# A change to a kernel

A Trainium2 kernel in Tile. Each change is traced through the code before it is run; then its result is given, and at the end why.

## The inputs

From the reference program:

~~~python
D_MODEL = 2048
BATCH = 1
SEQ = 256
DEPTH = 1
HEAD_DIM = 128
DIL_GROUPS = ((128, 1), (512, 4), (2048, 16))
HEADS_PER_DIL_GROUP = 4
N_HEADS_A = HEADS_PER_DIL_GROUP * len(DIL_GROUPS)
N_HEADS_B = 4
WIDTH_A = N_HEADS_A * HEAD_DIM
WIDTH_B = N_HEADS_B * HEAD_DIM
A_OUT = HEADS_PER_DIL_GROUP * HEAD_DIM
D_IN = 3 * WIDTH_A + 3 * WIDTH_B + 2 * D_MODEL
D_FF = 5632
CONV_WIDTH = 3
PLE_DIM = 256
BLOCK = 128
RMS_EPS = 1e-6
ALIBI_MAX = 8.0
N_Q_HEADS = 16
N_KV_HEADS = 2
HEAD_DIM_2 = 64
Q_PER_KV = N_Q_HEADS // N_KV_HEADS
WINDOW = 128
ATTN_WIDTH = N_Q_HEADS * HEAD_DIM_2
KV_WIDTH = N_KV_HEADS * HEAD_DIM_2
SSM_GROUP = 16
SSM_GROUPS = 32
SSM_WIDTH = SSM_GROUP * SSM_GROUPS
SSM_STATE = 64
DT_MIN = 0.001
DT_MAX = 0.1
IN_COLS = ATTN_WIDTH + 2 * KV_WIDTH + SSM_WIDTH + 2 * D_MODEL
NEG_BIG = -1e30
_drawn_inputs = setup_inputs
def setup_inputs(seed=0):
    out = dict(first_inputs(seed))
    for name, value in second_inputs(seed + 1).items():
        if name != "x":
            out[name + "_2"] = value
    return out
def setup_inputs(seed=0):
    import zlib
    import numpy as np
    out = dict(_drawn_inputs(seed))
    spreads = {}
    factors = {'conv_b': 6.741,
     'attn_norm_g_2': 8.0,
     'b_in_2': 8.0,
     'attn_sinks_2': 8.0,
     'ssm_a_re_2': 64.0,
     'ssm_a_im_2': 64.0,
     'ssm_log_dt_2': 64.0,
     'ssm_b_re_2': 64.0,
     'ssm_b_im_2': 64.0,
     'ssm_c_re_2': 64.0,
     'ssm_c_im_2': 64.0,
     'b_glu_2': 8.0,
     'ffn_norm_g_2': 5.733,
     'conv_b_2': 8.0,
     'final_norm_g_2': 7.775}
    for name, (base, spread) in spreads.items():
        noise = np.random.default_rng([zlib.crc32(name.encode()), seed]).standard_normal(out[name].shape)
        drawn = base * np.exp(spread * noise) if base else spread * noise
        out[name] = __import__('jax').numpy.asarray(drawn.astype(out[name].dtype))
    for name, factor in factors.items():
        out[name] = (out[name] * factor).astype(out[name].dtype)
    return out
~~~

## The kernel

This version passes the check below. Parts that the changes do not touch are left out, as marked.

~~~python
import math
from collections import deque
from contextlib import ExitStack
import numpy as np
import concourse.bass as bass
import concourse.tile as tile
from concourse import mybir
F32 = mybir.dt.float32
F32R = mybir.dt.float32r
BF16 = mybir.dt.bfloat16
I32 = mybir.dt.int32
AF = mybir.ActivationFunctionType
OP = mybir.AluOpType
AX = mybir.AxisListType
PSUM = bass.MemoryType.PSUM
D = 2048
DFF = 5632
EPS = 1e-6
BIG = 3e32
NB = DFF // 512
RAW_BUFS = 3
HL_BUFS = 4
LEAD = 3
T4_BUFS = 27
SLOW_BUDGET = 1.7
DEBT = 4.0
WARM = (4, 2, 3)
FIRST_SIZES = [1, 1, 2, 2, 2]
X_PIECES = {0: [0], 2: [1], 3: [2], 4: [3], 5: [4, 5], 6: [6, 7]}
BG_AT_ONCE = 2
def shape_constants():
    i = np.arange(128)
    d = (i[:, None] - i[None, :]).astype(np.float64)
    blocks = []
    for dil in (1, 4, 16):
        diag = np.where((d >= 0) & (d % dil == 0), d, BIG)
        off = d + 128
        off = np.where((off % dil == 0) & ((off <= 128) if dil == 1 else True), off, BIG)
        blocks += [off, diag]
    tri = (i[:, None] >= i[None, :]).astype(np.float64)
    ones = np.ones((128, 128))
    before = np.where(i[:, None] < i[None, :], 0.0, -1e30)
    neg = np.concatenate([before, np.zeros((128, 128)), before], 1)
    diag2 = np.where(d >= 0, d, BIG)
    off2 = np.where(d < 0, d + 128, BIG)
    par = np.zeros((128, 128))
    par[:, 0] = (i // 16) % 2 == 0
    par[:, 1] = (i // 16) % 2 == 1
    return np.concatenate(blocks + [tri, ones, neg, off2, diag2, np.eye(128), par], 1).astype(np.float32)
C_DIST, C_TRI, C_ONES, C_NEG, C_D2, C_ID, C_PAR = 0, 768, 896, 1024, 1408, 1664, 1792
SLOPES_1 = np.exp2(-8.0 * np.arange(1, 13, dtype=np.float32) / np.float32(12)).astype(np.float32)
SLOPES_2 = np.exp2(-8.0 * np.arange(1, 17, dtype=np.float32) / np.float32(16)).astype(np.float32)
def operand(x):
    return x[:, 0], x[:, 1], x
class Unit:
    def __init__(self, chunks, n, evac, pre=None, turned=False, mid=None, tail=0):
        self.mid, self.tail, self.kept = mid, tail, []
        self.chunks, self.n, self.evac, self.pre, self.turned = chunks, n, evac, pre, turned
        self.kh = 1024 // n if turned else 2
        self.banks = n // 128 if turned else 2
    def matmuls(self, nc, ps, ops, hi, lo, first, end, left):
        nk, n = len(ops), self.n
        if left < self.tail:
            self.kept.append((ops, hi, lo, first, end))
            for t in range(2 if end else 0):
                for x in self.kept:
                    self.products(nc, ps, *x, [(k, t) for k in range(len(x[0]))])
                if t == 0:
                    self.mid(ps)
            return
        order = [(k, t) for k in range(nk) for t in range(self.banks)]
        if end:
            order.sort(key=lambda kt: kt[1])
        half = len(order) // 2
        self.products(nc, ps, ops, hi, lo, first, end, order[:half])
        if self.mid and end:
            self.mid(ps)
        self.products(nc, ps, ops, hi, lo, first, end, order[half:])
    def products(self, nc, ps, ops, hi, lo, first, end, order):
        nk, n = len(ops), self.n
        for k, t in order:
            xh, xl, both = ops[k]
            s = slice(t * 128, t * 128 + 128)
            start, stop = first and k == 0, end and k == nk - 1
            if self.turned:
                nc.tensor.matmul(ps[t], hi[:, k, s], both, start=start, stop=False)
                nc.tensor.matmul(ps[t][:, 0:256], lo[:, k, s], xh, start=False, stop=stop)
            else:
                o = ps[t][:, :n]
                nc.tensor.matmul(o, xl[:, s], hi[:, k, :n], start=start, stop=False)
                nc.tensor.matmul(o, xh[:, s], hi[:, k, :n], start=False, stop=False)
                nc.tensor.matmul(o, xh[:, s], lo[:, k, :n], start=False, stop=stop)
class Prog:
    def __init__(self, tc, ctx, ins, out, tap=None):
        self.tc, self.nc, self.ins, self.out = tc, tc.nc, ins, out
        self.tap = tap or (lambda *a: None)
        pool = lambda name, bufs=1, **k: ctx.enter_context(tc.tile_pool(name=name, bufs=bufs, **k))
        self.p_raw = pool("raw", RAW_BUFS)
        self.p_hl = pool("hl", HL_BUFS)
        self.p_t4 = pool("t4", T4_BUFS)
        self.p_b16 = pool("b16", 2)
        self.p_row = pool("row", 2)
        self.p_sm = pool("sm", 4)
        self.p_c = pool("const", 1)
        self.p_acc = pool("acc", 4, space=PSUM)
        self.p_tp = pool("tp", 2, space=PSUM)
        self.p_ms = pool("ms", 2, space=PSUM)
        self.items = []
        self.fg = deque()
        self.bg = deque()
        self.slow = deque()
        self.born = {}
        self.hs = 0
        self.budget = SLOW_BUDGET
# ... lines 115 to 118 left out
    def name(self, s):
        self.n += 1
        return f"{s}_{self.n}"
    def t4(self, shape, dt=F32, name="t"):
        return self.p_t4.tile(shape, dt, name=self.name(name), tag="t4")
    def b16(self, shape, name="b"):
        return self.p_b16.tile(shape, F32, name=self.name(name), tag="b16")
    def sm(self, shape, name="s", dt=F32, bufs=4):
        return self.p_sm.tile(shape, dt, name=self.name(name), tag=f"sm{name}", bufs=bufs)
    def const(self, shape, name, dt=F32):
        return self.p_c.tile(shape, dt, name=name)
    def tp(self, shape):
        return self.p_tp.tile(shape, F32, name=self.name("tp"), tag="tp")
    def ms(self, shape):
        return self.p_ms.tile(shape, F32, name=self.name("ms"), tag="ms")
    def advance(self, q):
        while q:
            try:
                next(q[0])
                return
            except StopIteration:
                q.popleft()
    def job(self, gen):
        self.fg.append(gen)
        self.born[gen] = self.hs
    def charge(self, cost):
        self.budget -= cost
    def stage(self, q, job):
        try:
            self.charge(next(job) or 0)
        except StopIteration:
            q.remove(job)
    def step(self, moved):
        for _ in range(2 if len(self.fg) > 2 else 1):
            if not moved and self.fg and self.born[self.fg[0]] < self.hs:
                self.stage(self.fg, self.fg[0])
        for job in list(self.bg)[:self.at_once]:
            self.stage(self.bg, job)
        while self.slow and self.budget > 0:
            try:
                cost = next(self.slow[0])
            except StopIteration:
                self.slow.popleft()
                continue
            if not cost:
                break
            self.budget -= cost
        self.budget = min(SLOW_BUDGET, max(self.budget, -DEBT) + SLOW_BUDGET)
    def need(self, key):
        while key not in self.XT:
            if self.fg:
                self.advance(self.fg)
            else:
                assert self.bg or self.slow, f"nothing makes {key}"
                self.advance(self.bg or self.slow)
        return self.XT[key]
    def ahead(self, keys):
        moved = False
        for k in keys[self.hs:self.hs + 2]:
            if any(x not in self.XT for x in k):
                self.advance(self.fg)
                moved = True
        return moved
    def wait(self, *keys):
        while any(k not in self.XT for k in keys):
            yield
    def drain(self, q):
        while q:
            self.advance(q)
    def unit(self, w, k0, nk, n0, n, xt, evac, pre=None, sizes=None, turned=False, mid=None, tail=0):
        chunks, c = [], 0
        sizes = list(sizes or [])
        while c < nk:
            m = sizes.pop(0) if sizes else min(2048 // n if turned else 4, nk - c)
            chunks.append((w, k0 + c * 128, m, n0, n, [(xt, c + a) if isinstance(xt, str) else xt[c + a] for a in range(m)]))
            c += m
        self.items.append(Unit(chunks, n, evac, pre, turned, mid, tail))
    def call(self, fn):
        self.items.append(fn)
    def run(self, setup):
# ... lines 199 to 205 left out
        def dma(upto):
            while st["dma"] < min(upto, len(chunks)):
                i = st["dma"]
                w, k0, m, n0, n, _ = chunks[i][2]
                if i in self.pre_dma:
                    self.pre_dma[i]()
                kc = 2 * chunks[i][0].kh
                shape = [128, kc, 2048 // kc]
                raw = self.p_raw.tile(shape, F32, name=f"raw{i}", tag="raw")
                nc.sync.dma_start(raw[:, :m, :n], w[k0:k0 + m * 128, n0:n0 + n].rearrange("(k p) n -> p k n", p=128))
                raws[i] = raw
                st["dma"] += 1
        def split(upto):
            while st["half"] < min(upto, len(halves)):
# ... lines 220 to 224 left out
                hi = self.p_hl.tile([128, kh, 1024 // kh], F32R, name=f"hi{s}", tag="hi")
                lo = self.p_hl.tile([128, kh, 1024 // kh], F32R, name=f"lo{s}", tag="lo")
                raw = raws[ci][:, h:h + e, :n]
                nc.scalar.activation(hi[:, :e, :n], raw, AF.Copy)
                nc.vector.tensor_tensor(lo[:, :e, :n], raw, hi[:, :e, :n].bitcast(F32), op=OP.subtract)
                his[s], los[s] = hi, lo
                st["half"] += 1
                if h + kh >= m:
                    del raws[ci]
        dma(RAW_BUFS)
        for u in self.items:
            if not isinstance(u, Unit):
                u()
                continue
            if u.pre:
                u.pre()
            ps = None
            for i, c in enumerate(u.chunks):
                _, _, m, _, n, xt = c
                for h in range(0, m, u.kh):
                    ops = [self.need(x) for x in xt[h:h + u.kh]]
                    split(self.hs + 1)
                    if ps is None:
                        ps = [self.p_acc.tile([128, 512], F32, name=self.name("acc"), tag="acc")
                              for _ in range(u.banks)]
                    hi, lo = his.pop(self.hs), los.pop(self.hs)
                    end = i == len(u.chunks) - 1 and h + u.kh >= m
                    left = sum(-(-x[2] // u.kh) for x in u.chunks[i:]) - h // u.kh - 1
                    u.matmuls(nc, ps, ops, hi, lo, i == 0 and h == 0, end, left)
                    nxt = self.hs + min(LEAD, self.hs + 1) + 1
                    split(nxt)
                    dma((halves[nxt][0] if nxt < len(halves) else len(chunks)) + RAW_BUFS)
                    self.hs += 1
                    if end:
# ... lines 259 to 263 left out
    def transpose(self, out, in_):
        n = in_.shape[0]
        self.nc.tensor.transpose(out, in_, self.ident[:n, :n])
    def cols(self, specs, ahead=2, wait=3):
        nc = self.nc
        pend = deque()
        for spec in list(specs) + [None] * ahead:
            if spec is not None:
                rows, dst = spec
                r = self.p_row.tile([128, 128], F32, name=self.name("rows"), tag="rows", bufs=3)
# ... lines 274 to 276 left out
                pend.append((r, dst))
            if len(pend) > ahead or (spec is None and pend):
                r, dst = pend.popleft()
                n = dst.shape[1]
# ... lines 281 to 285 left out
    def row_bcast(self, vec):
        r = self.p_row.tile([128, 512], F32, name=self.name("gb"), tag="gb")
        n = vec.shape[-1]
        self.nc.gpsimd.dma_start(r[:, :n], bass.AP(tensor=vec.tensor, offset=vec.offset, ap=[[0, 128], [1, n]]))
        return r
    def split_to(self, dst, src):
        hi, lo = dst
        self.nc.scalar.activation(hi, src, AF.Copy)
        self.nc.vector.tensor_tensor(lo, src, hi.bitcast(F32), op=OP.subtract)
    def xt_job(self, name, kt0, X, gain=None, nk=4):
        nc = self.nc
        for a0 in range(0, nk, 2):
# ... lines 298 to 305 left out
            else:
                for a in range(m):
                    k = kt0 + a0 + a
                    nc.scalar.activation(xt[:, a, 0], ps[:, a], AF.Copy, scale=gain[:, k:k + 1])
                for a in range(m):
                    k = kt0 + a0 + a
# ... lines 312 to 316 left out
    def rstd_begin(self, ss):
        v = self.sm([128, 2], "v")
        self.nc.vector.tensor_reduce(v, ss[:, :, 0:3], axis=AX.X, op=OP.add)
        self.nc.vector.tensor_scalar(v, v, 0.5 / D, 0.5 * EPS, op0=OP.mult, op1=OP.add)
        return v
    def rstd(self, ss, v, name, urgent=True, cols=(0, 1)):
        nc = self.nc
# ... lines 324 to 332 left out
        for it in range(3):
# ... lines 334 to 345 left out
            y = y2
        return out
    def square(self, ss, t, j, x):
        junk = self.p_row.tile([128, 512], BF16, name=self.name("junk"), tag="junk", bufs=1)
        self.nc.scalar.activation(junk[:, :x.shape[-1]], x, AF.Square, accum_out=ss[:, t, j:j + 1])
    def rows(self, r):
        p = self.tp([128, 2, 128])
        for t in range(2):
            self.transpose(p[:, t], r[:, t:t + 1].to_broadcast([128, 128]))
        o = self.p_row.tile([128, 2, 128], F32, name=self.name("R"), tag="gb")
        self.nc.scalar.activation(o, p, AF.Copy)
        return o.rearrange("p t n -> p (t n)")[:, None, :].to_broadcast([128, 2, 256])
    def sum_parts(self, o, ps):
        for a in range(2):
            self.nc.scalar.activation(o[:, a], ps[a][:, 256:512], AF.Copy)
        for a in range(2):
            self.nc.vector.tensor_tensor(o[:, a], o[:, a], ps[a][:, 0:256], op=OP.add)
    def evac_scaled(self, ps, rstd, name):
        o = self.t4([128, 2, 512], name=name)
        for t in range(2):
            self.nc.scalar.activation(o[:, t, :], ps[t], AF.Copy, scale=rstd[:, t:t + 1])
        return o
def first_block(P):
    nc, I = P.nc, P.ins
    w_in = I["w_in"][0]
    S = {}
    C = I["shape_consts"]
    tok = lambda ap: ap.rearrange("(t p) n -> p t n", p=128)
    def setup():
# ... lines 375 to 377 left out
        P.ident = P.const([128, 128], "ident")
        nc.sync.dma_start(P.ident, C[:, C_ID:C_ID + 128])
        def warm_up(n):
            p = P.ms([128, 512])
            for _ in range(n):
                nc.tensor.matmul(p, warm[:, 0, :128], warm[:, 1], start=True, stop=True)
# ... lines 384 to 386 left out
        P.g_mix = P.const([128, 16], "g_mix")
        r = P.p_row.tile([128, 128], F32, name=P.name("rows"), tag="rows", bufs=3)
# ... lines 389 to 394 left out
        def before_first():
            P.advance(P.fg)
            warm_up(WARM[2])
        P.items.insert(0, before_first)
    def load_x(dst, n0, n):
        nc.sync.dma_start(dst[:, :, n0:n0 + n], tok(I["x"][0])[:, :, n0:n0 + n])
    def x_piece(i):
        for j in X_PIECES[i]:
            load_x(S["x"], 256 * j, 256)
    P.pre_dma = {i: (lambda i=i: x_piece(i)) for i in X_PIECES}
# ... lines 405 to 422 left out
    def columns():
        rows = lambda ap: ap.rearrange("o (r c) -> (o r) c", c=128)
        P.g_ffn = P.const([128, 16], "g_ffn")
        P.cw1 = P.const([128, 4, 88], "cw1")
        cw = I["conv_w"][0].rearrange("w (r c) -> w r c", c=128)
        specs = [(rows(I["g_ffn_pre"]), P.g_ffn)] + [(cw[w], P.cw1[:, w]) for w in range(3)]
        specs.append((rows(I["conv_b"]), P.cw1[:, 3]))
        yield from P.cols(specs + second_columns(P))
        nc.vector.tensor_scalar(P.bq, P.bq, 0.125, None, op0=OP.mult)
    def alloc_heads(key, how):
        def go():
            S[key] = how()
        return go
    def rows(q):
        if ("R", q) not in S:
            S["R", q] = P.rows(P.need("rstdq" if q else "rstd"))
        return S["R", q]
    def qk(key, n0, q, sizes=None):
        def evac(ps, i):
            o = S[key][:, 2 * i:2 * i + 2]
            P.sum_parts(o, ps)
            def job():
                nc.vector.tensor_tensor(o, o, rows(q), op=OP.mult)
                if i:
                    P.XT[key] = True
                yield
            P.job(job())
        def both(ps):
            for i in range(2):
                evac(ps[2 * i:2 * i + 2], i)
# ... lines 453 to 457 left out
    def vv(key, n0):
        def evac(ps):
            for t in range(2):
                nc.scalar.activation(S[key][:, t], ps[t], AF.Copy, scale=P.need("rstd")[:, t:t + 1])
            P.XT[key] = True
        P.unit(w_in, 0, 16, n0, 512, "u", evac)
    def heads4(name):
        return P.t4([128, 4, 256], name=name)
    def stick(h):
        yield from P.wait("qb", "kb")
# ... lines 468 to 471 left out
        yb = S["yb", h // 2]
        z = P.ms([128, 384])
        nc.tensor.matmul(z[:, 0:256], k[:, h, 0:128], q[:, h, :], start=True, stop=True)
        nc.tensor.matmul(z[:, 256:384], k[:, h, 128:256], q[:, h, 128:256], start=True, stop=True)
# ... lines 476 to 483 left out
        yield
        r = P.ms([128, 384])
        nc.tensor.matmul(r[:, 0:128], tri, sp[:, 0:128], start=True, stop=True)
        nc.tensor.matmul(r[:, 128:256], tri, sp[:, 128:256], start=True, stop=False)
# ... lines 488 to 494 left out
        v = S["vb"]
        o = P.ms([128, 256])
        hs = slice(h * 128, (h + 1) * 128)
        nc.tensor.matmul(o[:, 0:128], v[:, 0, hs], zm[:, 0:128], start=True, stop=True)
# ... lines 499 to 503 left out
    def start_stick():
        P.bg.extend(stick(h) for h in range(4))
    def dilated(s, qt):
        yield from P.wait(*[f"{c}a{g}" for g in range(3) for c in "qkv"])
        nk = 1 + qt
        n = 3 * nk * 128
        sc = P.t4([128, n], name="sc")
        qs = slice(qt * 128, (qt + 1) * 128)
        parts = [(0, 1, 2)] if qt == 0 else [(0, 1), (2,)]
        for part in parts:
            p = P.ms([128, len(part), nk * 128])
            for i, g in enumerate(part):
                nc.tensor.matmul(p[:, i], S[f"qa{g}"][:, s, qs], S[f"ka{g}"][:, s, 0:nk * 128], start=True, stop=True)
            for i, g in enumerate(part):
                c0 = g * 256
                sl = -float(SLOPES_1[4 * g + s])
                dist = S["cA"][:, c0 + 256 - nk * 128:c0 + 256]
                nc.vector.scalar_tensor_tensor(sc[:, g * nk * 128:(g + 1) * nk * 128], dist, sl, p[:, i],
                                               op0=OP.mult, op1=OP.add)
            yield
        m = P.sm([128, 3], "mx")
        nc.vector.tensor_reduce(m[:, 0:1], sc, axis=AX.X, op=OP.max, negate=True)
        nc.scalar.activation(sc, sc, AF.Exp, bias=m[:, 0:1], accum_out=m[:, 1:2])
        nc.vector.reciprocal(m[:, 2:3], m[:, 1:2])
        nc.vector.tensor_scalar(sc, sc, m[:, 2:3], None, op0=OP.mult)
        yield
        yield
        pt = P.t4([128, n], name="pt")
        for b0 in range(0, 3 * nk, 4):
            b1 = min(3 * nk, b0 + 4)
            p = P.ms([128, 512])
            for b in range(b0, b1):
                P.transpose(p[:, (b - b0) * 128:(b - b0 + 1) * 128], sc[:, b * 128:(b + 1) * 128])
            nc.scalar.activation(pt[:, b0 * 128:b1 * 128], p[:, :(b1 - b0) * 128], AF.Copy)
            yield
        if qt == 0 and s % 2 == 0:
            S["ya", s // 2] = P.t4([128, 2, 2, 256], F32R, "ya")
        ya = S["ya", s // 2][:, s % 2]
        o = P.ms([128, 128])
        for g in range(3):
            for b in range(nk):
                i = g * nk + b
                nc.tensor.matmul(o, S[f"va{g}"][:, b, s * 128:(s + 1) * 128], pt[:, i * 128:(i + 1) * 128],
                                 start=i == 0, stop=i == 3 * nk - 1)
        P.split_to((ya[:, 0, qs], ya[:, 1, qs]), o)
# ... lines 549 to 551 left out
    P.setup = setup
    for key, n0 in (("qb", 4608), ("kb", 5120)):
        P.call(alloc_heads(key, lambda key=key: heads4(key)))
# ... lines 555 to 559 left out
    def alloc_A():
        big = [P.b16([128, 4, 1024], "qkv") for _ in range(2)]
        for i, key in enumerate(A_keys):
            buf = big[i // 4][:, i % 4] if i < 8 else P.t4([128, 1024], name=key)
            S[key] = buf.rearrange("p (h t) -> p h t", h=2 if key[0] == "v" else 4)
# ... lines 565 to 571 left out
    def gate_unit(c, j):
        def evac(ps):
            gates[c, j] = P.evac_scaled(ps, P.need("rstd"), "g" + c)
        P.unit(w_in, 0, 16, 6144 + (2048 if c == "b" else 0) + 512 * j, 512, "u", evac)
    def branch(c, j):
        def pre():
            g = gates[c, j]
            nc.scalar.activation(g, g, AF.Sigmoid)
        def evac(ps):
            g = gates[c, j]
            for t in range(2):
                nc.vector.tensor_tensor(g[:, t], g[:, t], ps[t], op=OP.mult)
            if c == "b":
                ga = gates.pop(("a", j))
                nc.vector.tensor_tensor(ga, ga, g, op=OP.add)
                gates.pop(("b", j))
                P.job(P.xt_job("mix", 4 * j, ga))
# ... lines 589 to 599 left out
    def start_out():
        S["ss1"] = P.const([128, 2, 4], "ss1")
        S["ss2"] = P.const([128, 2, 4], "ss2")
        P.h = P.b16([128, 2, D], "h")
        for j in range(4):
            load_x(P.h, 512 * j, 512)
        pe = P.t4([128, 2, 256], name="p")
        nc.gpsimd.dma_start(pe, tok(I["p"][0, 0]))
        P.job(P.xt_job("p", 0, pe, nk=2))
    def out_unit(j):
        def pre():
            S["gb", j] = P.row_bcast(I["g_mix_post"][0, 512 * j:512 * (j + 1)])
        def evac(ps):
            f = fgs[j] = P.t4([128, 2, 512], name="fg")
            gb = S.pop(("gb", j))
            for t in range(2):
                P.square(S["ss1"], t, j, ps[t])
                if j == 3:
                    nc.scalar.activation(f[:, t], ps[t], AF.Copy)
            if j == 2:
                S["v1"] = P.rstd_begin(S["ss1"])
# ... lines 621 to 628 left out
    def normed(name, rstd, fs, gb, gain):
        def add(i):
            if i < 8:
                f, c = fs(i // 2), slice(256 * (i % 2), 256 * (i % 2) + 256)
                for t in range(2):
                    if i >= 6:
                        nc.vector.tensor_tensor(f[:, t, c], f[:, t, c], gb[:, c], op=OP.mult)
                    hi = P.h[:, t, 256 * i:256 * i + 256]
                    nc.vector.scalar_tensor_tensor(hi, f[:, t, c], rstd[:, t:t + 1], hi, op0=OP.mult, op1=OP.add)
# ... lines 638 to 641 left out
        for j in range(4):
            for i, _ in enumerate(P.xt_job(name, 4 * j, P.h[:, :, j * 512:(j + 1) * 512], gain)):
                add(2 * j + i + 2)
                if i == 1 and gain is not None:
                    for t in range(2):
                        P.square(S["ss2"], t, j, P.h[:, t, j * 512:(j + 1) * 512])
                yield
    def norm_job(gb):
        yield from normed("h", S["rstd1"], lambda j: fgs[j], gb, P.g_ffn)
        fgs.clear()
        P.XT["rstd_f"] = P.rstd(S["ss2"], P.rstd_begin(S["ss2"]), "rstd2", urgent=False)
        yield
    P.e = {}
    def e_unit(j):
        def evac(ps):
            P.e[j] = P.t4([128, 2, 512], name="e")
            for t in range(2):
                nc.scalar.activation(P.e[j][:, t], ps[t], AF.Copy)
            P.charge(9)
        P.unit(I["w_ple_in"][0], 0, 2, 512 * j, 512, "p", evac, mid=(lambda ps: P.advance(P.fg)) if j % 2 else None)
# ... lines 662 to 666 left out
    def start_ffn():
        S["f"] = P.b16([128, 2, D], "f")
    def down(ps, j, first, last):
        f = S["f"][:, :, j * 512:(j + 1) * 512]
        for t in range(2):
            if first:
                nc.scalar.activation(f[:, t], ps[t], AF.Copy)
            else:
                nc.vector.tensor_tensor(f[:, t], f[:, t], ps[t], op=OP.add)
# ... lines 676 to 695 left out
    P.ss_x2 = None
# ... lines 697 to 707 left out
            def job():
                yield from P.xt_job("x2", 4 * j, hj, P.g_attn)
                for t in range(2):
                    P.square(P.ss_x2, t, j, hj[:, t])
                if j == 3:
                    P.XT["rstd_x2"] = P.rstd(P.ss_x2, P.rstd_begin(P.ss_x2), "rstd4", urgent=False)
                yield
# ... lines 715 to 718 left out
def ffn(P, w_up, w_down, xt, rstd, cw, gelu, conv_value, down, last_pre, before_last=None, last_how={}):
    nc = P.nc
    R = {}
    def rows():
        if not R:
            R[0] = P.rows(rstd())
        return R[0]
    def conv(src, dst, f):
        c = cw()
        for a in range(2):
            nc.scalar.activation(dst[:, a], src[:, a], AF.Identity, scale=c[:, 2, f + a:f + a + 1],
                                 bias=c[:, 3, f + a:f + a + 1])
        for a in range(2):
            for w, sh in ((1, 1), (0, 2)):
                nc.vector.scalar_tensor_tensor(dst[:, a, sh:], src[:, a, :256 - sh], c[:, w, f + a:f + a + 1],
                                               dst[:, a, sh:], op0=OP.mult, op1=OP.add)
    def features(ps):
        o = P.t4([128, 2, 2, 256], name="up")
        P.sum_parts(o[:, 0], ps)
        return o
    G = {}
    def gate_evac(b):
        def evac(ps):
            o = features(ps)
            def job():
                src, dst = o[:, 0], o[:, 1]
                nc.vector.tensor_tensor(src, src, rows(), op=OP.mult)
                conv(src, dst, 2 * b)
                yield
                nc.scalar.activation(dst, dst, gelu)
                G[b] = dst
            P.job(job())
        return evac
    def value_evac(b):
        def evac(ps):
# ... lines 754 to 768 left out
            P.job(job())
        return evac
    def ups(b):
        cols = (0, DFF) if conv_value else (DFF, 0)
        if b == 0:
            P.unit(w_up, 0, 16, cols[0], 512, xt, lambda ps: [gate_evac(i)(ps[2 * i:2 * i + 2]) for i in range(2)], turned=True)
        for i in (2 * b, 2 * b + 1):
            if b:
                P.unit(w_up, 0, 16, cols[0] + 256 * i, 256, xt, gate_evac(i), turned=True)
            P.unit(w_up, 0, 16, cols[1] + 256 * i, 256, xt, value_evac(i), turned=True)
    def downs(b0, b1):
        for j in range(4):
            P.unit(w_down, b0 * 512, 4 * (b1 - b0), 512 * j, 512,
                   [(xt + "g", 4 * b0 + k) for k in range(4 * (b1 - b0))],
                   lambda ps, j=j: down(ps, j, b0 == 0, b1 == NB),
                   (lambda j=j: last_pre(j)) if b1 == NB else None,
                   **(last_how if b1 == NB and j == 3 else {}))
    for b in (0, 1, 2, 3):
        ups(b)
# ... lines 788 to 799 left out
def second_columns(P):
    nc, I = P.nc, P.ins
    rows = lambda ap: ap.rearrange("o (r c) -> (o r) c", c=128)
    P.g_attn = P.const([128, 16], "g_attn")
    P.g_ffn2 = P.const([128, 16], "g_ffn2")
    P.cw2 = P.const([128, 4, 44], "cw2")
    P.bq = P.const([128, 8], "bq")
    P.bu = P.const([128, 4], "bu")
    P.bk = P.const([128, 2], "bk")
    P.dskip = P.const([128, 4], "dskip")
# ... lines 810 to 813 left out
    P.sinks = P.const([128, 16], "sinks")
    P.bv = P.const([128, 128], "bv")
    for dst, src in ((P.sinks, I["attn_sinks_2"][0]), (P.bv, b[0, 1152:1280])):
        nc.gpsimd.dma_start(dst, bass.AP(tensor=src.tensor, offset=src.offset, ap=[[0, 128], [1, src.shape[0]]]))
    return [(rows(I["attn_norm_g_2"]), P.g_attn), (rows(I["ffn_norm_g_2"]), P.g_ffn2)] + \
        [(cw[w], P.cw2[:, w]) for w in range(3)] + \
        [(rows(I["conv_b_2"]), P.cw2[:, 3]), (rows(b[:, 0:1024]), P.bq), (rows(b[:, 1280:1792]), P.bu),
         (rows(I["ssm_d_2"]), P.dskip), ((kb, lambda r: r[:2].rearrange("k (d e) -> k d e", d=2)), P.bk)]
def second_block(P):
    nc, I = P.nc, P.ins
    w_in, b_in = I["w_in_2"][0], I["b_in_2"][0]
    S = {}
    C = I["shape_consts"]
    rstd = lambda: P.need("rstd_x2")
    def ssm_params():
        w = P.t4([128, 64, 16], name="ssmw")
        n_used = [0]
        def col():
            n_used[0] += 1
            return w[:, n_used[0] - 1]
        tt = lambda o, a, b, op: nc.gpsimd.tensor_tensor(o, a, b, op=op)
        ts = lambda o, a, s1, s2, o0, o1=OP.bypass: nc.gpsimd.tensor_scalar(o, a, s1, s2, op0=o0, op1=o1)
# ... lines 836 to 841 left out
        L = P.t4([128, 1024], name="Lbc")
# ... lines 843 to 849 left out
        r = P.p_row.tile([128, 128], F32, name=P.name("rows"), tag="rows", bufs=3)
# ... lines 851 to 876 left out
        tab = P.t4([128, 1024], name="tab")
        PW = S["PW"] = tab[:, 0:512].rearrange("p (r i j) -> p r i j", r=2, i=16)
        AR = S["AR"] = tab[:, 512:832].rearrange("p (c l h r i) -> p c l h r i", c=2, l=5, h=2, r=2)
        pw = lambda ri, j0, j1: PW[:, ri, :, j0 - 1:j1]
        ar, ai = PW[:, 0, :, 0], PW[:, 1, :, 0]
        tt(ar, mag, cos, OP.mult)
        tt(ai, mag, sin, OP.mult)
        nr, den, zr, zi = col(), col(), col(), col()
        ts(nr, ar, -1.0, None, OP.add)
        tt(den, a_re, a_re, OP.mult)
        tt(t, a_im, a_im, OP.mult)
        tt(den, den, t, OP.add)
        nc.vector.reciprocal(den, den)
        tt(zr, nr, a_re, OP.mult)
        tt(t, ai, a_im, OP.mult)
        tt(zr, zr, t, OP.add)
        tt(zr, zr, den, OP.mult)
        tt(zi, ai, a_re, OP.mult)
        tt(t, nr, a_im, OP.mult)
        tt(zi, zi, t, OP.subtract)
        tt(zi, zi, den, OP.mult)
        yield
        zb = lambda z: z[:, :, None].to_broadcast([128, 16, 16])
        BP = P.t4([128, 2, 16, 32], name="BP")
        nc.gpsimd.memset(BP, 0.0)
        m = P.t4([128, 4, 16, 16], name="bm")
        tt(m[:, 0], Lb[:, 0], zb(zr), OP.mult)
        tt(m[:, 1], Lb[:, 1], zb(zi), OP.mult)
        tt(m[:, 2], Lb[:, 1], zb(zr), OP.mult)
        tt(m[:, 3], Lb[:, 0], zb(zi), OP.mult)
        yield
        for q in range(2):
            ps = slice(64 * q, 64 * q + 64)
            for ri, op in ((0, OP.subtract), (1, OP.add)):
                tt(BP[ps, ri, :, 16 * q:16 * q + 16], m[ps, 2 * ri], m[ps, 2 * ri + 1], op)
        yield
        yield
        BT = S["BT"] = P.t4([128, 2, 4, 128], name="BT")
        for ri in range(2):
            p = P.ms([128, 512])
            for kt in range(4):
                P.transpose(p[:, kt * 128:(kt + 1) * 128], BP[:, ri, 4 * kt:4 * kt + 4, :].rearrange("p s h -> p (s h)"))
            nc.scalar.activation(BT[:, ri], p, AF.Copy)
            yield
        CP = P.t4([128, 2, 4, 2, 64], name="CP")
        for ri in range(2):
            for q in range(2):
                ts(CP[:, ri, :, q], Lc[:, ri], par[:, q:q + 1], 1.0 - 2.0 * ri, OP.mult, OP.mult)
        CT = S["CT"] = P.t4([128, 2, 4, 128], name="CT")
        yield
        yield
        for ri in range(2):
            p = P.ms([128, 512])
            for kt in range(4):
                P.transpose(p[:, kt * 128:(kt + 1) * 128], CP[:, ri, kt].rearrange("p q e -> p (q e)"))
            nc.scalar.activation(CT[:, ri], p, AF.Copy)
            yield
        def cmul(o, a, b, tmp):
            (orr, oi), (xr, xi), (yr, yi) = o, a, b
            tt(tmp[0], xr, yr, OP.mult)
            tt(tmp[1], xi, yi, OP.mult)
            tt(tmp[2], xr, yi, OP.mult)
            tt(tmp[3], xi, yr, OP.mult)
            tt(orr, tmp[0], tmp[1], OP.subtract)
            tt(oi, tmp[2], tmp[3], OP.add)
        for n in (1, 2, 4, 8):
            tmp = [m[:, i, :, 0:n] for i in range(4)]
            top = [PW[:, ri, :, n - 1:n].to_broadcast([128, 16, n]) for ri in range(2)]
            cmul([pw(ri, n + 1, 2 * n) for ri in range(2)], [pw(ri, 1, n) for ri in range(2)], top, tmp)
            yield
        cur = (PW[:, 0, :, 15], PW[:, 1, :, 15])
        for lev in range(5):
            src = (PW[:, 0, :, 0], PW[:, 1, :, 0]) if lev == 0 else cur
            for hf in range(2):
                s8 = slice(8 * hf, 8 * hf + 8)
                for ri in range(2):
                    nc.gpsimd.tensor_copy(AR[:, 0, lev, hf, ri], src[0][:, s8])
                    ts(AR[:, 1, lev, hf, ri], src[1][:, s8], 1.0 - 2.0 * ri, None, OP.mult)
            if 1 <= lev < 4:
                nxt = (col(), col())
                cmul(nxt, cur, cur, [m[:, i, :, 0] for i in range(4)])
                cur = nxt
            yield
        P.XT["ssm"] = True
        yield
    P.ssm_params = ssm_params
    def ssm():
        yield from P.wait("ssm", "uT")
        uT, BT, CT, PW, AR = S["uT"], S["BT"], S["CT"], S["PW"], S["AR"]
        tt = lambda o, a, b, op: nc.vector.tensor_tensor(o, a, b, op=op)
        y = P.t4([128, 4, 256], name="y")
        for hf in range(2):
            X = P.b16([128, 2, 8, 16, 16], "xs")
            for i in range(8):
                kt, sub = 2 * hf + i // 4, i % 4
                rows = slice(32 * sub, 32 * sub + 32)
                p = P.ms([128, 2, 256])
                for ri in range(2):
                    nc.tensor.matmul(p[:, ri], BT[rows, ri, kt], uT[rows, kt], start=True, stop=True)
                nc.scalar.activation(X[:, :, i].rearrange("p r b j -> p r (b j)"), p, AF.Copy)
                yield
            m = P.t4([128, 1024], name="scan")
            m2 = P.t4([128, 1024], name="scan")
            def level(lev, src, dst):
                n = src.shape[-1]
                A = [AR[:, c, lev, hf, :, :, None].to_broadcast([128, 2, 8, n]) for c in range(2)]
                v = [z[:, :16 * n].rearrange("p (r i b) -> p r i b", r=2, i=8) for z in (m, m2)]
                tt(v[0], A[0], src, OP.mult)
                tt(v[1], A[1], src, OP.mult)
                yield 0.7
                tt(dst, dst, v[0], OP.add)
                for ri in range(2):
                    tt(dst[:, ri], dst[:, ri], v[1][:, 1 - ri], OP.add)
            for j in range(1, 16):
                yield from level(0, X[..., j - 1], X[..., j])
                yield 0.9
            for lev in range(1, 5):
                d = 1 << (lev - 1)
                yield from level(lev, X[:, :, :, 0:16 - d, 15], X[:, :, :, d:16, 15])
                yield 0.9
            for i0 in (0, 4):
                sh = [128, 4, 15, 15]
                v = [z[:, :900].rearrange("p (i b j) -> p i b j", i=4, b=15) for z in (m, m2)]
                c = [X[:, ri, i0:i0 + 4, 0:15, 15:16].to_broadcast(sh) for ri in range(2)]
                a = [PW[:, ri, 8 * hf + i0:8 * hf + i0 + 4, None, 0:15].to_broadcast(sh) for ri in range(2)]
                x = [X[:, ri, i0:i0 + 4, 1:16, 0:15] for ri in range(2)]
                for ro, ra, rc, op in ((0, 0, 0, OP.add), (0, 1, 1, OP.subtract), (1, 0, 1, OP.add), (1, 1, 0, OP.add)):
                    z = v[ra]
                    tt(z, a[ra], c[rc], OP.mult)
                    yield 1.0
                    tt(x[ro], x[ro], z, op)
                    yield 1.0
            yield
            yield
            for kt in (2 * hf, 2 * hf + 1):
                p = P.ms([128, 256])
                for sub in range(4):
                    i = 4 * (kt - 2 * hf) + sub
                    o = p[32 * sub:32 * sub + 32]
                    for ri in range(2):
                        nc.tensor.matmul(o, CT[:, ri, kt, 32 * sub:32 * sub + 32],
                                         X[:, ri, i].rearrange("p b j -> p (b j)"), start=ri == 0, stop=ri == 1)
                nc.vector.scalar_tensor_tensor(y[:, kt], uT[:, kt], P.dskip[:, kt:kt + 1], p, op0=OP.mult, op1=OP.add)
                yield
        nc.scalar.activation(y, y, AF.Gelu)
        yield
        for k0 in (0, 2):
            t = P.t4([128, 2, 2, 256], F32R, "ys")
            P.split_to((t[:, :, 0], t[:, :, 1]), y[:, k0:k0 + 2])
            for a in range(2):
                P.XT["ys", k0 + a] = operand(t[:, a])
        yield
    def features(ps, key, dst, scale, bias):
        tk = P.evac_scaled(ps, rstd(), "tk")
        def job():
            for a0 in (0, 2):
                pt = P.tp([128, 2, 256])
                for a in range(2):
                    for t in range(2):
                        P.transpose(pt[:, a, t * 128:(t + 1) * 128], tk[:, t, (a0 + a) * 128:(a0 + a + 1) * 128])
                for a in range(2):
                    k = a0 + a
                    nc.scalar.activation(dst()[:, k], pt[:, a], AF.Identity, scale=scale, bias=bias(k))
                yield
            P.XT[key] = True
        P.job(job())
    def proj(n0, n, evac, pre=None):
        P.unit(w_in, 0, 16, n0, n, "x2", evac, pre)
    def alloc(key, shape):
        def go():
            S[key] = P.t4(shape, name=key)
        P.call(go)
    P.call(lambda: P.slow.append(ssm()))
    alloc("uT", [128, 4, 256])
    proj(1280, 512, lambda ps: features(ps, "uT", lambda: S["uT"], 1.0, lambda k: P.bu[:, k:k + 1]))
    def kv_evac(ps):
        tk = P.t4([128, 2, 2, 2, 64], name="ktok")
        for t in range(2):
            for d in range(2):
                nc.scalar.activation(tk[:, t, :, d], ps[t][:, 0:128].rearrange("p (k e) -> p k e", k=2), AF.Copy,
                                     scale=rstd()[:, t:t + 1])
            nc.vector.scalar_tensor_tensor(S["v"][:, t * 128:(t + 1) * 128], ps[t][:, 128:256], rstd()[:, t:t + 1],
                                           P.bv, op0=OP.mult, op1=OP.add)
        def job():
            pt = P.tp([128, 2, 256])
            for g in range(2):
                for t in range(2):
                    P.transpose(pt[:, g, t * 128:(t + 1) * 128], tk[:, t, g].rearrange("p d e -> p (d e)"))
            for g in range(2):
                nc.scalar.activation(S["kd"][:, g], pt[:, g], AF.Identity, bias=P.bk[:, g:g + 1])
            P.XT["kd"] = True
            yield
        P.job(job())
    def alloc_kv():
        t = P.t4([128, 1024], name="kv")
        S["v"] = t[:, 256:512]
        S["kd"] = t[:, 512:1024].rearrange("p (a n) -> p a n", a=2)
        S["d2"] = t[:, 0:256]
        nc.gpsimd.dma_start(S["d2"], C[:, C_D2:C_D2 + 256])
    P.call(alloc_kv)
    P.call(lambda: setattr(P, "at_once", 1))
    proj(1024, 256, kv_evac)
    def window(g, qt):
        yield from P.wait("kd", f"q{g}")
        nk = 1 + qt
        w = nk * 128
        qs = slice(qt * 128, qt * 128 + 128)
        q, kd, v = S[f"q{g}"], S["kd"], S["v"]
        sc = [P.t4([128, 4, w], name="sc2") for _ in range(2)]
        dist = S["d2"][:, 256 - w:256]
        for turn in range(2):
            p = [P.ms([128, 2, w]) for _ in range(2)]
            for i in range(2):
                for hq in range(2):
                    par = (hq + turn) % 2
                    half = slice(64 * par, 64 * par + 64)
                    nc.tensor.matmul(p[hq][:, i], q[half, 2 * hq + i, qs], kd[half, g, 0:w], start=True, stop=True)
            for i in range(2):
                for hq in range(2):
                    h = 2 * i + (hq + turn) % 2
                    nc.vector.scalar_tensor_tensor(sc[hq][:, h], dist, -float(SLOPES_2[8 * g + 4 * hq + h]), p[hq][:, i],
                                                   op0=OP.mult, op1=OP.add)
            yield 0.66 * nk
        st = P.sm([128, 4, 8], "st", bufs=2)
        sink = P.sinks[:, 8 * g:8 * g + 8]
        m, l, e, r = st[:, 0], st[:, 1], st[:, 2], st[:, 3]
        nc.vector.tensor_reduce(m[:, 0:4], sc[0], axis=AX.X, op=OP.max)
        yield 0.55 * nk
        nc.vector.tensor_reduce(m[:, 4:8], sc[1], axis=AX.X, op=OP.max)
        nc.vector.tensor_tensor(m, m, sink, op=OP.max)
        nc.vector.tensor_tensor(e, sink, m, op=OP.subtract)
        nc.vector.tensor_scalar(m, m, -1.0, None, op0=OP.mult)
        for hq in range(2):
            for h in range(4):
                i = 4 * hq + h
                nc.scalar.activation(sc[hq][:, h], sc[hq][:, h], AF.Exp, bias=m[:, i:i + 1], accum_out=l[:, i:i + 1])
        nc.scalar.activation(e, e, AF.Exp)
        yield 0.5 + 0.55 * nk
        yield
        nc.vector.tensor_tensor(l, l, e, op=OP.add)
        nc.vector.reciprocal(r, l)
        per = 4 // nk
        pt = [P.t4([128, 4, w], name="pt2") for _ in range(2)]
        for i0 in range(0, 4, per):
            for hq in range(2):
                p = P.ms([128, per, w])
                for i in range(per):
                    for b in range(nk):
                        P.transpose(p[:, i, b * 128:(b + 1) * 128], sc[hq][:, i0 + i, b * 128:(b + 1) * 128])
                nc.scalar.activation(pt[hq][:, i0:i0 + per], p, AF.Copy)
            yield
        yield
        ob = [s.rearrange("p a n -> p (a n)")[:, 0:256] for s in sc]
        for hq in range(2):
            o = P.ms([128, 4, 64])
            for i in range(4):
                for b in range(nk):
                    nc.tensor.matmul(o[:, i], pt[hq][:, i, b * 128:(b + 1) * 128],
                                     v[:, b * 128 + 64 * g:b * 128 + 64 * g + 64], start=b == 0, stop=b == nk - 1)
            nc.vector.tensor_tensor(ob[hq].rearrange("p (a e) -> p a e", a=4), o,
                                    r[:, 4 * hq:4 * hq + 4, None].to_broadcast([128, 4, 64]), op=OP.mult)
        yield 0.8
        yield
        for hq in range(2):
            kp = 4 * g + 2 * hq
            if qt == 0:
                S["at", kp] = P.t4([128, 2, 2, 256], F32R, "at")
            at = S["at", kp]
            p = P.ms([128, 2, 128])
            for a in range(2):
                P.transpose(p[:, a], ob[hq][:, a * 128:(a + 1) * 128])
            P.split_to((at[:, :, 0, qs], at[:, :, 1, qs]), p)
            if qt == 1:
                for a in range(2):
                    P.XT["at", kp + a] = operand(at[:, a])
        yield 0.8
    for g in range(2):
        alloc(f"q{g}", [128, 4, 256])
        proj(512 * g, 512, lambda ps, g=g: features(ps, f"q{g}", lambda: S[f"q{g}"], 0.125,
                                                    lambda k: P.bq[:, 4 * g + k:4 * g + k + 1]))
        P.call(lambda g=g: P.bg.extend([window(g, 0), window(g, 1)]))
    gates = {}
    def gate_unit(c, j):
        n0 = {"a": 1792, "s": 3840}[c] + 512 * j
        def pre():
            S["gb", c, j] = P.row_bcast(b_in[n0:n0 + 512])
        def evac(ps):
            gb = S.pop(("gb", c, j))
            o = gates[c, j] = P.t4([128, 2, 512], name="g" + c)
            for t in range(2):
                nc.vector.scalar_tensor_tensor(o[:, t], ps[t], rstd()[:, t:t + 1], gb, op0=OP.mult, op1=OP.add)
            P.charge(1.3)
        proj(n0, 512, evac, pre)
    def branch(c, j):
        def pre():
            g = gates[c, j]
            nc.scalar.activation(g, g, AF.Sigmoid)
        def evac(ps):
            g = gates[c, j]
            for t in range(2):
                nc.vector.tensor_tensor(g[:, t], g[:, t], ps[t], op=OP.mult)
            if c == "s":
                ga = gates.pop(("a", j))
                nc.vector.tensor_tensor(ga, ga, g, op=OP.add)
                gates.pop((c, j))
                P.job(P.xt_job("mg", 4 * j, ga))
        w, nk, xt = {"a": (I["w_branch_attn_2"][0], 8, "at"), "s": (I["w_branch_ssm_2"][0], 4, "sg")}[c]
        P.unit(w, 0, nk, 512 * j, 512, xt, evac, pre)
    def glu_unit(i):
        def evac(ps):
            gb = S["bglu"][:, 512 * i:512 * i + 512]
            o = P.t4([128, 2, 512], name="glu")
            for t in range(2):
                nc.vector.tensor_tensor(o[:, t], ps[t], gb, op=OP.add)
            if i == 0:
                S["glu"] = o
            else:
                nc.scalar.activation(o, o, AF.Sigmoid)
                nc.vector.tensor_tensor(S["glu"], S["glu"], o, op=OP.mult)
                P.job(P.xt_job("sg", 0, S.pop("glu")))
        P.unit(I["w_glu_2"][0], 0, 4, 512 * i, 512, "ys", evac)
    def load_bglu():
        S["bglu"] = P.t4([128, 1024], name="bglu")
        v = I["b_glu_2"][0]
        nc.gpsimd.dma_start(S["bglu"], bass.AP(tensor=v.tensor, offset=v.offset, ap=[[0, 128], [1, 1024]]))
    for c in "as":
        for j in range(4):
            gate_unit(c, j)
    P.call(load_bglu)
    for j in range(4):
        if j == 3:
            glu_unit(0)
            glu_unit(1)
        branch("a", j)
    for j in range(4):
        branch("s", j)
    S["ss"] = None
    def out_unit(j):
        def evac(ps):
            if S["ss"] is None:
                S["ss"] = P.const([128, 2, 4], "ss5")
            hj = P.h[:, :, j * 512:(j + 1) * 512]
            for t in range(2):
                nc.vector.tensor_tensor(hj[:, t], hj[:, t], ps[t], op=OP.add)
            def job():
                yield from P.xt_job("hx", 4 * j, hj, P.g_ffn2)
                for t in range(2):
                    P.square(S["ss"], t, j, hj[:, t])
                if j == 3:
                    P.XT["rstd_hx"] = P.rstd(S["ss"], P.rstd_begin(S["ss"]), "rstd5", urgent=False)
                yield
# ... lines 1228 to 1231 left out
    def down(ps, j, first, last):
        hj = P.h[:, :, j * 512:(j + 1) * 512]
        if first and j == 0:
            S["ss6"] = P.const([128, 2, 4], "ss6")
        if last and j == 3:
            final(ps, 1)
            return
        for t in range(2):
            nc.vector.tensor_tensor(hj[:, t], hj[:, t], ps[t], op=OP.add)
# ... lines 1241 to 1248 left out
    def final(ps, t):
# ... lines 1250 to 1253 left out
        for j in (0, 1, 3, 2):
            hj = h[:, j * 512:(j + 1) * 512]
            if j in (1, 2):
                nc.scalar.activation(hj, hj, AF.Copy, scale=r)
            elif j == 0:
                nc.vector.tensor_scalar(hj, hj, r, None, op0=OP.mult)
            else:
                nc.vector.scalar_tensor_tensor(hj, hj, r, S["gb", "final", 3], op0=OP.mult, op1=OP.mult)
# ... lines 1262 to 1265 left out
def two_pi_parts():
    rest, parts = 2 * math.pi, []
    for bits in (11, 11, 11):
        e = math.floor(math.log2(rest))
        q = 2.0 ** (e - bits + 1)
        p = math.floor(rest / q) * q
        parts.append(p)
        rest -= p
    return parts + [float(np.float32(rest))]
_INS = ['x', 'p', 'g_mix_pre', 'w_in', 'w_branch_a', 'w_branch_b', 'w_out', 'g_mix_post', 'g_ffn_pre', 'w_up',
        'conv_w', 'conv_b', 'w_down', 'g_ffn_post', 'w_ple_in', 'w_ple_gate', 'attn_norm_g_2', 'w_in_2', 'b_in_2',
# ... lines 1277 to 1279 left out
def body(tc, ins, out):
    with ExitStack() as ctx:
        P = Prog(tc, ctx, ins, out)
        ctx.enter_context(tc.manual_schedule())
        first_block(P)
        second_block(P)
        P.run(P.setup)
def kernel(**inputs):
# ... lines 1288 to 1293 left out
    for name, a in data.items():
        arrays[f"in_{name}_dram"] = a
        ins[name] = nc.dram_tensor(f"in_{name}_dram", a.shape, mybir.dt.from_np(a.dtype), kind="ExternalInput").ap()
    out = nc.dram_tensor("out_0_dram", (1, 256, D), F32, kind="ExternalOutput").ap()
    with tile.TileContext(nc) as tc:
        body(tc, ins, out)
    r = _run(nc, [arrays], core_ids=[0])
    return r.results[0]["out_0_dram"]
~~~

## The check

Each version is built for the chip and then run in the instruction-level simulator with its race detector on. The run must end, and the outputs must be finite and agree with the reference within bounds. A version can fail by a data race, a semaphore race, a deadlock, NaN or inf, wrong values, a read of memory that it has not written, or a refusal by the build. The simulator fills memory that was never written with NaN and refuses most reads of bytes that still belong to an earlier tile. Tile gives a tile its slot at its first write; tiles of one tag take their slots in the order in which the code first writes them, while other ready work may be reordered; a deadlock over slots is found when the kernel is built.

## Change 1, to the kernel above

~~~diff
--- before.py
+++ after.py
@@ -18,10 +18,10 @@
 EPS = 1e-6
 BIG = 3e32
 NB = DFF // 512
-RAW_BUFS = 3
+RAW_BUFS = 4
 HL_BUFS = 4
 LEAD = 3
-T4_BUFS = 27
+T4_BUFS = 25
 SLOW_BUDGET = 1.7
 DEBT = 4.0
 WARM = (4, 2, 3)
@@ -1082,7 +1082,12 @@
         w = nk * 128
         qs = slice(qt * 128, qt * 128 + 128)
         q, kd, v = S[f"q{g}"], S["kd"], S["v"]
-        sc = [P.t4([128, 4, w], name="sc2") for _ in range(2)]
+        def eight(name):
+            if nk == 2:
+                return [P.t4([128, 4, w], name=name) for _ in range(2)]
+            t = P.t4([128, 8, w], name=name)
+            return [t[:, 0:4], t[:, 4:8]]
+        sc = eight("sc2")
         dist = S["d2"][:, 256 - w:256]
         for turn in range(2):
             p = [P.ms([128, 2, w]) for _ in range(2)]
@@ -1116,7 +1121,7 @@
         nc.vector.tensor_tensor(l, l, e, op=OP.add)
         nc.vector.reciprocal(r, l)
         per = 4 // nk
-        pt = [P.t4([128, 4, w], name="pt2") for _ in range(2)]
+        pt = eight("pt2")
         for i0 in range(0, 4, per):
             for hq in range(2):
                 p = P.ms([128, per, w])
~~~

### Trace

1. The diff, hunk by hunk.
 - `RAW_BUFS = 3` becomes 4: one more slot of tag `raw`, and deeper weight prefetch in `dma()`.
 - `T4_BUFS = 27` becomes 25: two fewer slots of tag `t4`.
 - In `window`, `sc` comes from `eight("sc2")`. At `nk == 2` that is two `[128, 4, 256]` tiles as before. At `nk == 1` it is one `[128, 8, 128]` tile cut into `t[:, 0:4]` and `t[:, 4:8]`.
 - `pt` comes from `eight("pt2")` the same way.

2. Space. A `raw` slot is `[128, kc, 2048 // kc]` F32, 8192 bytes per partition. The largest `t4` shapes printed are 1024 F32 (`[128, 4, 256]`, `[128, 2, 2, 256]`, `[128, 64, 16]`), 4096 bytes. The new `[128, 8, 128]` is also 1024 F32, so the slot size stays. The sum changes by +8192 - 8192 = 0 bytes, which leaves no refusal for space.

3. Prefetch. `dma(RAW_BUFS)` now issues chunks 0 to 3. Chunk 3 runs `pre_dma[3]`, which loads piece 2 into `S["x"]`; `pre_dma[0]` already needs that tile in the same call, so it exists if the old version ran. In steady state, with `nxt` in chunk c, chunks up to c+3 are issued: c, c+1, c+2, c+3 make 4 raw tiles in 4 slots, and chunk c-1 has been fully split by then. The last trips are cut by `min(upto, len(chunks))`. The ring holds.

4. Views at `nk == 1`. Does `ob` still address the right bytes? `s.rearrange("p a n -> p (a n)")[:, 0:256]` on `t[:, 0:4]` covers elements 0 to 255, and on `t[:, 4:8]` elements 512 to 767. They do not overlap. The score writes `sc[hq][:, h]` fill all 8 blocks before `tensor_reduce`. The two `pt` activations cover `pt[0][:, 0:4]` and `pt[1][:, 0:4]`, all that the value matmuls read. Operands are F32 in SBUF, as before. Values are unchanged and nothing unwritten is read.

5. Slots of `t4`. A tile keeps its slot from its first write to its last access. Are there ever more than 25 live in code order? The savings apply only to windows with `qt == 0`; windows with `qt == 1` still take two `sc2` and two `pt2`. Timing is needed. Count half-steps from the start of the `q1` unit; each 16-k unit of `kh` 2 takes 8. The call of `step` lies in omitted lines; its use of `self.hs` in `ahead` and `born` suggests once per half-step, and that is taken here.

6. Windows. `start`: `q0` is published by the third `next` of its job, about half-step 3. `at_once` is 1, so they run one after another. A `qt == 0` window takes 11 `next` calls (10 yields and the stop): half-steps 3 to 13. A `qt == 1` window takes 12: 14 to 25. Then `window(1, 0)` runs 26 to 36 and `window(1, 1)` 37 to 48. In the last, the two turns are at 37 and 38, the `pt2` loop at 42 and 43, the value matmuls at 45, and the final transposes at 47. The gate evacuations write `gates["a", j]` at the ends of half-steps 15, 23, 31, 39.

7. Live tiles at half-step 42.
 - `x2`: 16 k-tiles. `xt[:, a, 0]` with `a` over `m`, and `range(0, nk, 2)`, give two k per tile, so 8 tiles. All gate units up to `("s", 3)` still read them: 8. (The allocation itself lies in left-out lines of `xt_job`.)
 - `kv`: `v` is read at 45: 1.
 - `uT`: read by `ssm` to its end: 1. `tab` and `CT`: 2.
 - `sc2` two and `pt2` two: 4.
 - `at`: `S["at", kp]` for kp 0, 2, 4, 6, made by the `qt == 0` windows and read by the attention branch later: 4.
 - gates a0 to a3, read by `branch`: 4.
 The sum is 24 before the rest of `ssm`. `q1` is dead after the second turn.

8. The rest of `ssm` at that time. It starts when `uT` appears, near -13, with eight zero-cost yields. Costed yields of one half total 15×1.6 + 4×1.6 + 8×2.0 = 46.4, against 1.7 per half-step less what windows and gates charge. `window(0,0)` charges about 4.5 and `window(0,1)` about 6.9. The first half then ends around 32 to 36.
 - If the first half is still scanning: `BT` plus two `scan` tiles, 3 more: 27.
 - If it lies in the second half's eight projection steps: `BT` and `y`, 2 more: 26.
 - If the second half is scanning: `y` and two `scan`, `BT` being dead: 27.
 Every one of these is above 25 and none above 27, the old constant; the old version therefore fits, which agrees with its passing. The estimate could shift by several half-steps without bringing the sum to 25, unless `ssm` has not reached its scan at all or has finished, and the cost sums speak against both.

9. What happens at the 26th tile? `pt2` is first written by `nc.scalar.activation(pt[hq]...)`. Could it simply wait for a tile to be freed? `sc2` is freed only after `ob` and the last transposes, which need `pt2`. `x2` ends with later gate units on TensorE, whose `hi` splits are ScalarE activations behind the blocked one. The body is traced under `tc.manual_schedule()`, which keeps ScalarE's instructions in the order in which the code writes them. VectorE's `lo` splits need those `hi` tiles, so VectorE stops too, and with it the scan that would free `scan`. Gates and `at` wait for branches later still. `kv` waits for matmuls that read `pt2`. Nothing can be released: a cycle over slots.

10. Does the `qt == 0` saving help anyway? `window(1, 0)` gives up its one `sc2` and one `pt2` before 37, while the count at 42 involves only `window(1, 1)`. Earlier, at `window(0, 1)` near 20: 8 + `uT`, `kv`, `BT`, `CT`, `tab` 5 + scan 2 + `q1` 1 + 4 + `at` 2 + gate 1 = 23, which fits. So the peak sits where the diff saves nothing. The first block and the `ffn` counts depend on left-out lines and are not judged.

11. Weighing. Space, prefetch and the new views close. The `t4` count in `window(1, 1)` comes to 26 or 27 against 25 slots. It rests on the assumed step cadence, so some doubt remains. The forecast is a deadlock over `t4` slots, found when the kernel is built.

Verdict before the run: it deadlocks (chance of passing: 30 in 100).

### Result

The version deadlocked.

~~~text
DeadlockException: Deadlock detected!
Tile gb_754_14181 (needed by I-14182, InstDMACopy from kernel.py::289) is waiting for a slot of tag 'gb' of pool 'row' (bufs=2); all of that tag's slots are held by gb_729_13765, gb_750_13998.
Tile pt2_734_13810 (needed by I-13822, InstActivation from kernel.py::1131) is waiting for a slot of tag 't4' of pool 't4' (bufs=25); all of that tag's slots are held by BT_510_10407, CT_514_10468, at_667_12982, at_669_12988, at_711_13596, at_713_13602, ga_677_13094, ga_690_13312, ga_705_13525, ga_728_13749, kv_622_12251, pt2_733_13809, sc2_717_13662, sc2_718_13663, tab_503_10278, uT_605_12061, x2_581_11579, x2_583_11605, x2_590_11748, x2_592_11774, x2_599_11917, x2_601_11943, x2_609_12087, x2_611_12113, y_627_12321.
Tile raw297_13843 (needed by I-13844, InstDMACopy from kernel.py::215) is waiting for a slot of tag 'raw' of pool 'raw' (bufs=4); all of that tag's slots are held by raw293_13594, raw294_13660, raw295_13725, raw296_13785.
Tile ms_738_13845 (needed by I-13846, InstMatmult from kernel.py::266) is waiting for a slot of tag 'ms' of pool 'ms' (bufs=2); all of that tag's slots are held by ms_736_13817, ms_737_13823.
If the tiles on a line above must be live at the same time, raise bufs= for their tag or give some of them another tag.
  line 1303, in kernel: with tile.TileContext(nc) as tc:
~~~

## Trying a fix

Steps 7 and 9 found this fault. The message lists 25 `t4` holders, among them `BT_510`, `y_627`, both `sc2` and `pt2_733`; `pt2_734` is the 26th. That is step 8's projection case. The `gb`, `raw` and `ms` lines follow from it. At `nk == 2`, a repair can give up a slot.

~~~diff
--- before.py
+++ after.py
@@ -1122,5 +1122,5 @@
         nc.vector.reciprocal(r, l)
         per = 4 // nk
-        pt = eight("pt2")
+        pt = sc
         for i0 in range(0, 4, per):
             for hq in range(2):
~~~

Each PSUM copy returns to the `sc` blocks just transposed, and `ob` is written after their value matmuls. The blocked point drops to 24 tiles. When the second scan starts, `BT` and `kv` are dead: 20 others, two `sc2` and two `scan` make 24, a margin of one. Gate `("s", 2)` reaches 25, with no margin; `("s", 3)` follows the last `x2` read. Space is unchanged. Left-out lines and a later peak in the second `ffn` remain the risk, a moderate one. Chance of passing: 82 in 100.

The patched version passed the check.

The run confirms that the patched version builds and passes the check; it was not run on a chip. It does not confirm the counts of 24 and 25. The patch cures the fault by removing demand. It gives up the merged `pt2` tile, with `eight` left to `sc`, but no overlap that the printed lines show: each copy into `sc` already waited for its transposes, and each `ob` write for its value matmuls. No other printed place needs mending.

## Why change 1 failed

The cause is `T4_BUFS = 25` together with `eight`, which at `nk == 2` merges nothing. The deciding rule comes from the check: a tile gets its slot at its first write, and a deadlock over slots is found when the kernel is built. In `window(1, 1)` no holder can end before the next `pt2` is written. `T4_BUFS = 27` protected these lines before the change: it held the same 26.

On a chip. The build stops while the instructions are being ordered, so no program exists and nothing reaches a chip.

The trace in hindsight. Steps 7 and 8 decided it: 24 tiles plus `BT` and `y`, the second case of step 8. One claim in step 8 is false: "The estimate could shift by several half-steps without bringing the sum to 25, unless `ssm` has not reached its scan at all or has finished". After the first half's scan, before the first write of `y`, only `BT` is added, making 25. After the second half's last projection and before its scan's first write, `BT` is dead and only `y` is added, again 25; once that scan ends, `tab` is dead too and the sum is 24.

Steps 5 and 6 guessed at omitted calls of `step`; the result supports that cadence closely enough, since the block falls at the second `pt2` of `window(1, 1)`. Step 7's eight `x2` tiles, resting partly on left-out `xt_job` lines, are confirmed.

To carry over. When a change cuts the slots of a shared tag and offers merged tiles in exchange, recount the live tiles at the branch where the merge does not apply (here `nk == 2`), including tiles held by the interleaved jobs, and check whether any holder can end before the next write.
